# A change to a kernel

A Trainium2 kernel in raw Bass for eight cores. Each change is traced through the code before it is run; then its result is given, and at the end why.

## The inputs

From the reference program:

~~~python
D_MODEL = 1024
BATCH = 1
SEQ = 1024
DEPTH = 2
PLE_DIM = 256
N_MIXERS = 2
HEAD_DIM = 64
N_HEADS = D_MODEL // HEAD_DIM
ATTN_WIDTH = N_HEADS * HEAD_DIM
WIN_DIL = ((128, 1), (512, 4), (2048, 16))
N_GROUPS = len(WIN_DIL)
ROPE_THETA = 10000.0
CONV_WIDTH = 31
CONV_CH = D_MODEL
RMS_EPS = 1e-6
LN_EPS = 1e-5
NEG_INF = -1e30
ATTN_IN_COLS = 3 * N_GROUPS * ATTN_WIDTH + ATTN_WIDTH
CONV_IN_COLS = 3 * CONV_CH
N_ATTN_LAYERS = (DEPTH + 1) // 2
N_CONV_LAYERS = DEPTH // 2
kernel_name = "hybrid_dilated_attn_conformer_trunk"
_drawn_inputs = setup_inputs
def setup_inputs(seed: int = 0) -> dict:
    key = jax.random.key(seed)
    ks = jax.random.split(key, 16)
    nrm = jax.random.normal
    f32 = jnp.float32
    x = nrm(ks[0], (BATCH, SEQ, D_MODEL), f32)
    p = nrm(ks[1], (DEPTH, BATCH, SEQ, PLE_DIM), f32)
    offset = jax.random.randint(ks[2], (BATCH, 1), 0, SEQ, dtype=jnp.int32)
    positions = jnp.arange(SEQ, dtype=jnp.int32)[None, :] + offset
    pre_norm_g = 1.0 + 0.05 * nrm(ks[3], (DEPTH, D_MODEL), f32)
    post_norm_g = 1.0 + 0.05 * nrm(ks[4], (DEPTH, D_MODEL), f32)
    attn_w_in = nrm(ks[5], (N_ATTN_LAYERS, D_MODEL, ATTN_IN_COLS), f32) * D_MODEL ** -0.5
    attn_w_out = nrm(ks[6], (N_ATTN_LAYERS, ATTN_WIDTH, D_MODEL), f32) * ATTN_WIDTH ** -0.5
    conv_w_in = nrm(ks[7], (N_CONV_LAYERS, D_MODEL, CONV_IN_COLS), f32) * D_MODEL ** -0.5
    conv_dw_w = nrm(ks[8], (N_CONV_LAYERS, CONV_WIDTH, CONV_CH), f32) * CONV_WIDTH ** -0.5
    conv_dw_b = 0.02 * nrm(ks[9], (N_CONV_LAYERS, CONV_CH), f32)
    conv_ln_g = 1.0 + 0.05 * nrm(ks[10], (N_CONV_LAYERS, CONV_CH), f32)
    conv_ln_b = 0.02 * nrm(ks[11], (N_CONV_LAYERS, CONV_CH), f32)
    conv_w_out = nrm(ks[12], (N_CONV_LAYERS, CONV_CH, D_MODEL), f32) * CONV_CH ** -0.5
    ple_w_proj = nrm(ks[13], (DEPTH, PLE_DIM, D_MODEL), f32) * PLE_DIM ** -0.5
    ple_w_gate = nrm(ks[14], (DEPTH, D_MODEL, D_MODEL), f32) * D_MODEL ** -0.5
    return {"x": x, "p": p, "positions": positions,
            "pre_norm_g": pre_norm_g, "post_norm_g": post_norm_g,
            "attn_w_in": attn_w_in, "attn_w_out": attn_w_out,
            "conv_w_in": conv_w_in, "conv_dw_w": conv_dw_w, "conv_dw_b": conv_dw_b,
            "conv_ln_g": conv_ln_g, "conv_ln_b": conv_ln_b, "conv_w_out": conv_w_out,
            "ple_w_proj": ple_w_proj, "ple_w_gate": ple_w_gate}
def setup_inputs(seed=0):
    import zlib
    import numpy as np
    out = dict(_drawn_inputs(seed))
    spreads = {}
    factors = {'conv_dw_b': 2.687, 'conv_ln_b': 5.144}
    for name, (base, spread) in spreads.items():
        noise = np.random.default_rng([zlib.crc32(name.encode()), seed]).standard_normal(out[name].shape)
        drawn = base * np.exp(spread * noise) if base else spread * noise
        out[name] = jnp.asarray(drawn.astype(out[name].dtype))
    for name, factor in factors.items():
        out[name] = (out[name] * factor).astype(out[name].dtype)
    return out
~~~

## The kernel

This version passes the check below. Parts that the changes do not touch are left out, as marked.

~~~python
from contextlib import ExitStack
import numpy as np
import concourse.bass as bass
from concourse import mybir
F32 = mybir.dt.float32
F32R = mybir.dt.float32r
I32 = mybir.dt.int32
ACT = mybir.ActivationFunctionType
ALU = mybir.AluOpType
AXX = mybir.AxisListType.X
NCORES = 8
P = 128
SEQ, DM = 1024, 1024
KC = DM // P
OWN = SEQ // NCORES
HALO = 32
NQ = OWN + HALO
RES = 4
NL = SEQ // RES
NQL = NQ // RES
PLE = 256
HD = 64
# ... lines 23 to 29 left out
HALF = 512
L0, L1 = (NQ + 128) // RES, (NQ + 512) // RES
AT0, AT1, ATQ = NL - L0, NL - L1, NL - NQL
NROW = 2 * NQL
NK0 = RES * L0
KX0, KX1, KX2 = 0, NK0, NK0 + L1
NKEY = KX2 + NL
S_AT = HALF - KX2
# ... lines 38 to 45 left out
DEEP = NL // SUB
# ... lines 47 to 58 left out
K2, Q2, K1, Q1, K0, Q0, V0, V1 = range(8)
# ... lines 60 to 63 left out
W_X = [W_MIX + MIX.index(("x", k)) for k in range(KC)]
W_V2 = [W_MIX + MIX.index(("v", k)) for k in range(KC)]
W_OUT = [W_MIX + 2 * KC, 0]
W_GATE = [W_OUT[0] + KC, 0]
W_AB = W_GATE[0] + KC
W_Z = W_AB + 2 * KC
W_OUT[1] = W_Z + KC
W_GATE[1] = W_OUT[1] + KC
NBLK = W_GATE[1] + KC
# ... lines 73 to 79 stand in the diff
    own = sum(j in W_X or j == W_V2[-1] for j in range(PER_HP * HPAIRS, i + 1))
    USED.append(HPAIRS * len(CHUNK_LIST) + 1 + i - PER_HP * HPAIRS - own)
def wait(eng, sem, value):
    if value > 0:
        eng.wait_ge(sem, value)
def f(ap):
    return ap.bitcast(F32)
class Memory:
    def __init__(self, nc, ctx, prefix):
# ... lines 89 to 91 left out
    def ps(self, name, cols=HALF):
# ... lines 93 to 95 left out
def three_passes(pe, out, lhs, rhs, first=True, last=True):
    pe.matmul(out, lhs[0], rhs[0], start=first, stop=False)
    pe.matmul(out, lhs[0], rhs[1], start=False, stop=False)
    return pe.matmul(out, lhs[1], rhs[0], start=False, stop=last)
class Weights:
    def __init__(self, m, stream, tokens):
        self.stream, self.tokens = stream, tokens
        self.raw = [m.sb(f"w_raw{i}", [P, DM]) for i in range(NRAW)]
# ... lines 104 to 107 left out
        self.s_lo = m.sem("w_lo_done")
        self.s_mm = m.sem("products_done")
        self.s_px = m.sem("tokens_mixed")
        self.s_o2 = m.sem("third_group_done")
    def load(self, sp, i):
        before = i - NRAW
        if before in SPLIT:
            sp.wait_ge(self.s_lo, SPLIT.index(before) + 1)
        elif before in W_X:
            sp.wait_ge(self.s_px, RES * (W_X.index(before) + 1))
        elif before == W_V2[-1]:
            sp.wait_ge(self.s_o2, HPAIRS)
        elif before >= 0:
            sp.wait_ge(self.s_mm, USED[before])
        source = self.tokens[W_X.index(i)] if i in W_X else self.stream[i]
        sp.dma_start(self.raw[i % NRAW][:], source).then_inc(self.s_raw[i % NRAW], 16)
    def wait_raw(self, eng, i):
        eng.wait_ge(self.s_raw[i % NRAW], 16 * (i // NRAW + 1))
    def act_hi(self, act, n):
        if n < len(SPLIT):
            self.wait_raw(act, SPLIT[n])
            if n >= NW:
                act.wait_ge(self.s_mm, USED[SPLIT[n - NW]])
            act.activation(self.hi[n % NW][:], self.raw[SPLIT[n] % NRAW][:], ACT.Copy).then_inc(self.s_hi, 1)
    def lo_part(self, eng, n):
        if n < len(SPLIT):
            eng.wait_ge(self.s_hi, n + 1)
            eng.tensor_tensor(self.lo[n % NW][:], self.raw[SPLIT[n] % NRAW][:], f(self.hi[n % NW][:]),
                               ALU.subtract).then_inc(self.s_lo, 1)
    def parts(self, n, k):
        c = slice(k * P, (k + 1) * P)
        return self.hi[n % NW][:, c], self.lo[n % NW][:, c]
    def whole(self, i, k):
        return self.raw[i % NRAW][:, k * P:(k + 1) * P]
# ... lines 142 to 144 left out
OUT_PER_BANK = HALF // NQ
def output_bank(keep, c):
    return keep.bank_p[c // OUT_PER_BANK][:, c % OUT_PER_BANK * NQ:(c % OUT_PER_BANK + 1) * NQ]
QUERIES = (ATQ, (RES, NL), (NQL, 1))
SETS = {
    "2a": (0, (HALF, 1)),
    "2b": (HALF, (HALF, 1)),
    "1a": (AT1, (2, NL), (L1, 1)),
    "1b": (2 * NL + AT1, (2, NL), (L1, 1)),
    "0": (AT0, (RES, NL), (L0, 1)),
    "Q": QUERIES,
}
def attention(nc, a, keep):
# ... lines 158 to 164 stand in the diff
    IN_PART_CHUNKS = [c for c in KEY_CHUNKS if CHUNKS[c][1] != 1]
    NKHI = len(IN_PART_CHUNKS)
    QSTEPS = 5
    NVC, NVCOPY = 1 + RES, 3
    VCOPY = (1, 2, 2, 3, 3)
    ZRING = 4
    own_sizes = [min(P, NOWN - i * P) for i in range(OWN_TILES)]
    with ExitStack() as ctx:
        m = Memory(nc, ctx, "at")
        XSLOTS = 5
        places = m.sb("x_or_values_and_prob", [P, max(XSLOTS * SEQ + RES * P + NL, NVT * P + RES * NKEY + 2 * PTW)])
        x = [places[:, k * SEQ:(k + 1) * SEQ] for k in range(XSLOTS)]
# ... lines 177 to 181 left out
        x += [keep.cos[:], keep.sin[:], deep.rearrange("p a b -> p (a b)")[:, 0:SEQ]]
# ... lines 183 to 190 left out
        for g, n in enumerate((NK0, RES * L1, SEQ)):
            for table, name, shape in ((keys, "keys", [P, n]), (queries, "queries", [P, RES, NROW])):
                table[g] = [m.sb(f"{name}{g}_{part}", shape, F32R) for part in ("hi", "lo")] if g in IN_PARTS else m.sb(f"{name}{g}", shape)
        straight = [rope[:, i * HALF:(i + 1) * HALF] for i in range(2)]
        turned = [rope[:, (2 + i) * HALF:(3 + i) * HALF] for i in range(2)]
        q_turned = rope[:, 4 * HALF:4 * HALF + NQ]
# ... lines 197 to 199 left out
        bias = [m.sb(f"bias{s}", [NROW, 1]) for s in range(RES)]
        den = [m.sb(f"den{s}", [NROW, 1]) for s in range(RES)]
        rstd = m.sb("rstd", [P, SEQ])
        warm = m.sb("warm", [P, 1])
        v_all = m.sb("v_turned_in", [P, NK0 + 2 * NOWN])
        v_group0, v_pair = v_all[:, 0:NK0], v_all[:, NK0:].rearrange("p (r n) -> p r n", r=2)
        at_rstd = XSLOTS * SEQ + RES * P
        select = places[:, XSLOTS * SEQ:at_rstd].rearrange("p (r n) -> p r n", r=RES)
        rstd_c = places[:, at_rstd:at_rstd + NL]
# ... lines 209 to 215 stand in the diff
        halves = [slice(i * HALF, (i + 1) * HALF) for i in range(2)]
        bank_p, bank_s, bank_t, bank_o = keep.bank_p, keep.bank_s, keep.bank_t, keep.bank_o
        s_turn = m.sem("turned")
        s_consts = m.sem("constants_in")
        s_gain = m.sem("gain_in")
        s_rest = m.sem("rest_in")
        s_pos = m.sem("positions_in")
        s_x = [m.sem(f"x_in{k}") for k in range(KC)]
        s_const = m.sem("constants_set")
        s_ident = m.sem("ident_chain")
        s_sq = m.sem("squared")
        s_sum = m.sem("squares_summed")
# ... lines 228 to 265 left out
        EXTRA = {3: bank_s[:, halves[0]], 4: bank_s[:, halves[1]], 5: bank_t[:, halves[0]], 6: bank_t[:, halves[1]], CV + 1: bank_o[:]}
        piece_banks = [bank_t[:, halves[1]], bank_o[:]]
        def bank_of(hp, c):
            if hp == 0 and c in EXTRA:
                return EXTRA[c]
            return bank_p[(NCH * hp + c) % 3]
        def query_part(hp, c):
            return bank_of(hp, c)[:, NQ:2 * NQ]
# ... lines 274 to 277 left out
        px_banks = [(bank_p[0], bank_p[1]), (bank_p[2], bank_o)]
# ... lines 279 to 285 left out
        def chosen(ap, c):
            return cols(ap, *SETS[CHUNKS[c][0]])
        def like(ap, c):
            dims = [n for n, _ in SETS[CHUNKS[c][0]][1:]]
            return ap if len(dims) == 1 else ap.rearrange("p (a b) -> p a b", a=dims[0])
        def like_queries(ap):
            return ap.rearrange("p (a b) -> p a b", a=RES)
        def by_age(ap, c):
            return ap.rearrange("p (s m j) -> p s m j", m=DEEP, j=SUB) if CHUNKS[c][1] == 2 and c in KEY_CHUNKS else like(ap, c)
        def by_sub_residue(ap, c):
            return ap.rearrange("p (s j m) -> p s m j", m=DEEP, j=SUB) if CHUNKS[c][1] == 2 and c in KEY_CHUNKS else like(ap, c)
        TURNS = [("v", j) for j in range(NVC)] + [("p", t) for t in range(RES)]
        def turn_half(hp, what):
            n = len(TURNS) * hp + TURNS.index(what)
            before, (kind, i) = (n - 2) // len(TURNS), TURNS[(n - 2) % len(TURNS)]
            reader = (s_v, NVC * before + i + 1) if kind == "v" else (s_pT, RES * before + i + 1)
            return n % 2 * HALF, reader if n >= 2 else None
        with nc.Block() as block:
            @block.sync
            def _(sp):
# ... lines 306 to 316 stand in the diff
                    sp.dma_start(to, source).then_inc(s_rest, 16)
                for i in range(NRAW, W_OUT[0] + KC):
                    w.load(sp, i)
                sp.wait_ge(s_turn, NKQ * HPAIRS)
                for k in range(2):
                    sp.dma_start(keep.pw0[k][:], a.pw0[:, k, :]).then_inc(keep.s_pw0, 16)
                sp.wait_ge(w.s_mm, USED[W_ZA + HPAIRS - 1])
                sp.dma_start(keep.hq[:], a.xq).then_inc(keep.s_x, 16)
                for i in range(W_GATE[0], W_GATE[0] + KC - 2):
                    w.load(sp, i)
                sp.wait_ge(s_rest, 16 * len(rest))
            @block.tensor
            def _(pe):
                def chunk_read(i):
# ... lines 331 to 337 left out
                    else:
                        pe.wait_ge(s_vT, NVCOPY * h0 + c0 - CV + 1)
                def new_chunk(hp, c):
# ... lines 341 to 348 left out
                    return bank_of(hp, c)
                def project(hp, c):
                    i = PER_HP * hp + CHUNKS[c][2]
                    out = new_chunk(hp, c)
                    if i in SPLIT:
                        n = SPLIT.index(i)
                        pe.wait_ge(w.s_lo, n + 1)
                        for k in range(KC):
                            last = three_passes(pe, like(out[:, 0:SIZES[c]], c), w.parts(n, k), [chosen(part[:, k, :], c) for part in h],
                                                k == 0, k == KC - 1)
                    else:
                        w.wait_raw(pe, i)
                        for k in range(KC):
                            last = pe.matmul(out[:, 0:NQ], w.whole(i, k), keep.hq[:, k, :], start=k == 0, stop=k == KC - 1)
                    last.then_inc(w.s_mm, 1)
# ... lines 364 to 372 left out
                def scores(hp, s):
# ... lines 374 to 376 left out
                    wait(pe, s_mask, n)
                    for g, at, k in ((0, KX0, slice(0, NK0)), (1, KX1, slice(s * L1, (s + 1) * L1)), (2, KX2, slice(s * NL, (s + 1) * NL))):
                        c = S_AT + at
                        out = bank_s[0:NROW, c:c + k.stop - k.start]
                        if g in IN_PARTS:
                            last = three_passes(pe, out, [part[:, s, :] for part in queries[g]], [part[:, k] for part in keys[g]])
# ... lines 383 to 385 left out
                def transpose(hp, s):
                    at, reader = turn_half(hp, ("p", s))
                    pe.wait_ge(s_norm, 4 * hp + s + 1)
                    pe.wait_ge(*reader)
                    square = keep.ident[0:NROW, 0:NROW]
                    for i in range(NTILE):
                        size = min(P, KX2 - i * P)
                        pe.transpose(bank_t[0:size, at + i * NROW:at + (i + 1) * NROW], prob[s][:, i * P:i * P + size], square)
                    for t in range(NPAIR):
                        i = NTILE + t
                        last = pe.transpose(bank_t[:, at + i * NROW:at + (i + 1) * NROW], prob[s][:, KX2 + t * P:KX2 + (t + 1) * P], square)
                    last.then_inc(s_tr, 1)
                def times_v(hp, u):
# ... lines 399 to 401 left out
                    wait(pe, s_o, n)
# ... lines 403 to 405 left out
                    outs = [bank_o[row, 0:2 * NQL].rearrange("p (t n) -> p t n", t=2) for row in heads]
                    for i in range(T0):
                        for e, row in enumerate(heads):
                            at = i * NROW + e * NQL
                            pe.matmul(outs[e], values[:, i, row], probT[:, :, at:at + NQL], start=i == 0, stop=False)
                    jobs = [(T0 + (2 * u + t) * OWN_TILES + i, size, T0 + i, t) for t in range(2) for i, size in enumerate(own_sizes)]
                    for i, (tile, size, c, t) in enumerate(jobs):
                        for e, row in enumerate(heads):
                            at = c * NROW + e * NQL
                            last = pe.matmul(outs[e][:, t, :], values[0:size, tile, row], probT[0:size, t, at:at + NQL],
# ... lines 416 to 421 stand in the diff
                        pe.wait_ge(s_hhi, k + 1)
                        pe.wait_ge(s_hlo, k + 1)
                        for c, half in enumerate(halves):
# ... lines 425 to 437 stand in the diff
                    if piece == 0:
                        pe.wait_ge(s_const, 2)
                        pe.wait_ge(s_tab, 1)
                    wait(pe, s_read, piece - 1)
                    source, _, half = PIECES[piece]
                    for i in range(2):
                        last = pe.matmul(piece_banks[piece % 2][:, i * NL:(i + 1) * NL], select[:, 2 * half + i, :], source, start=True, stop=True)
                    last.then_inc(s_spread, 1)
                def turn_rstd():
# ... lines 447 to 449 left out
                    for i in range(T0):
                        pe.matmul(bank_o[:, i:i + 1], rv_group0[:, i * P:(i + 1) * P], one, start=True, stop=True)
                    for s in range(RES):
                        for i, size in enumerate(own_sizes):
                            n = T0 + s * OWN_TILES + i
                            pe.matmul(bank_o[0:size, n:n + 1], rv_own[:, s, i * P:i * P + size], one, start=True, stop=True)
                        for j in range(SUB):
                            n, row = NVT + s * NPAIR + j // 2, slice(j % 2 * DEEP, (j % 2 + 1) * DEEP)
                            last = pe.matmul(bank_o[row, n:n + 1], cols(rstd[:], s * NL + j, (DEEP, SUB)), one, start=True, stop=True)
                    last.then_inc(s_rturn, 1)
                def project_z(hp):
# ... lines 461 to 465 left out
                    last.then_inc(w.s_mm, 1)
# ... lines 467 to 485 left out
                def third_group(k, part):
                    i = W_V2[k]
                    if part == 0:
# ... lines 489 to 492 left out
                    for hp in range(part * each, (part + 1) * each):
# ... lines 494 to 501 left out
                    if k < KC - 1 and part == 1:
                        last.then_inc(w.s_mm, 1)
                def output(k):
# ... lines 505 to 510 left out
                    last.then_inc(w.s_mm, 1)
                first_keys()
                pe.wait_ge(s_hq, KC)
                for hp in range(HPAIRS):
                    if hp > 0:
                        project(hp, 0)
                        scores(hp - 1, 2)
                        transpose_v(hp - 1, 3)
                        project(hp, 1)
# ... lines 520 to 529 stand in the diff
                        transpose(hp - 1, 2)
# ... lines 531 to 546 stand in the diff
                        times_v(hp - 1, 1)
                    project(hp, CV + 1)
                    scores(hp, 0)
                    transpose_v(hp, 0)
                    project(hp, CV + 2)
                    scores(hp, 1)
                    for j in (1, 2):
                        transpose_v(hp, j)
                    if hp == 0:
# ... lines 556 to 576 left out
                for k in range(KC + 1):
                    for part in range(2):
                        if k < KC:
                            mix(k, 2 * part)
                            mix(k, 2 * part + 1)
                        if k > 0:
                            third_group(k - 1, part)
# ... lines 584 to 586 left out
            def _(act):
# ... lines 588 to 590 left out
                def v_copy(hp, j):
                    c = CV + j
                    source = bank_of(hp, c)[:, 0:SIZES[c]]
                    act.wait_ge(w.s_mm, NCH * hp + c + 1)
                    if j == 0:
                        wait(act, s_vtr, NVC * hp)
                        act.activation(v_group0, source, ACT.Copy).then_inc(s_vT, 1)
                    else:
# ... lines 599 to 602 left out
                        act.activation(v_pair[:, :, NX0:], like(source, c), ACT.Copy).then_inc(s_vT, 1)
# ... lines 604 to 606 left out
                def prob_copy(hp, s):
# ... lines 608 to 610 left out
                    wait(act, s_pv, n // 2)
# ... lines 612 to 618 left out
                        r = NVT + s * NPAIR + t
                        for odd in range(2):
                            rows = slice(odd * DEEP, (odd + 1) * DEEP)
                            source = cols(bank_t[rows, :], at + (NTILE + t) * NROW + 2 * t + odd, (2, NQL), (NQD, SUB))
                            to = deep[rows, NPAIR * s + t, hp * 2 * NQD:(hp + 1) * 2 * NQD].rearrange("p (e n) -> p e n", e=2)
                            last = act.activation(to, source, ACT.Copy, scale=rcol[rows, r:r + 1])
                    last.then_inc(s_pT, 1)
                def mixed_copy(k, s):
                    act.wait_ge(w.s_px, RES * k + s + 1)
# ... lines 628 to 651 stand in the diff
                act.wait_ge(s_chain, ANGLES)
                for i in range(2):
                    last = act.activation(table[i], table[i], ACT.Sin)
                last.then_inc(s_sin, 1)
                w.act_hi(act, 2)
                act.wait_ge(s_hlo, KC)
                act.wait_ge(s_hq, KC)
                for piece, (_, to, half) in enumerate(PIECES):
                    if piece == 4:
                        w.act_hi(act, 3)
                    act.wait_ge(s_spread, piece + 1)
                    act.activation(to[:, halves[half]], piece_banks[piece % 2], ACT.Copy,
                                   scale=keep.consts[:, 1:2] if to is keep.sin else 1.0).then_inc(s_read, 1)
                act.wait_ge(s_read, len(PIECES))
                act.activation(like(rv_group0, CV), chosen(rstd[:], CV), ACT.Copy).then_inc(s_rv0, 1)
                act.activation(rv_own[:, :, NX0:], cols(rstd[:], AT1, (RES, NL), (L1, 1)), ACT.Copy)
                act.wait_ge(s_rv0, 1)
                act.activation(rv_own[:, :, 0:NX0], rv_group0[:, T0 * P:].unsqueeze(1).broadcast_to([P, RES, NX0]), ACT.Copy).then_inc(s_rv, 1)
                for hp in range(HPAIRS + 1):
# ... lines 671 to 677 left out
                    if hp == 1:
                        act.wait_ge(s_rturn, 1)
                        act.activation(rcol[:], bank_o[:, 0:NRC], ACT.Copy).then_inc(s_rcol, 1)
# ... lines 681 to 710 left out
            def _(pool):
                def rotate(hp, j):
                    c, slot = KEY_CHUNKS[j], (NKC * hp + j) % 2
                    pool.wait_ge(s_turn, NKQ * hp + c + 1)
                    wait(pool, s_sc, 4 * hp if j > 0 else max(0, 4 * hp - 2))
                    g, to = CHUNKS[c][1], slice(KPLACE[c], KPLACE[c] + SIZES[c])
                    cos_part, sin_part = straight[slot][:, 0:SIZES[c]], turned[slot][:, 0:SIZES[c]]
                    if g in IN_PARTS:
                        hi, lo = (part[:, to] for part in keys[g])
# ... lines 720 to 726 left out
                pool.memset(keep.ones[:], 1.0).then_inc(s_const, 1)
                pool.memset(keep.ident[:], 0.0).then_inc(s_ident, 1)
                pool.wait_ge(s_ident, 1)
                pool.affine_select(out=keep.ident[:], in_=keep.ident[:], compare_op=ALU.not_equal, fill=1.0,
                                   base=0, pattern=[[-1, P]], channel_multiplier=1).then_inc(s_ident, 1)
                pool.wait_ge(s_ident, 2)
                pool.tensor_copy(select.rearrange("p r (g i) -> p r g i", g=4),
                                 keep.ident.rearrange("p (r i) -> p r i", r=RES).unsqueeze(2).broadcast_to([P, RES, 4, 32])).then_inc(s_const, 1)
                pool.wait_ge(s_gain, 16)
                for k in range(KC):
# ... lines 737 to 744 stand in the diff
                    if now and before:
                        w.lo_part(pool, n + 2)
                    if now:
                        for j in range(NKC):
                            if j == 2:
                                w.lo_part(pool, n + 3)
                            if j == 4:
                                w.lo_part(pool, n + 4)
                            rotate(hp, j)
                        for i in range(5, 7):
                            w.lo_part(pool, n + i)
            @block.vector
            def _(dve):
                def turn(hp, c):
                    n = SIZES[c]
                    src = bank_of(hp, c)
                    dve.wait_ge(w.s_mm, NCH * hp + c + 1)
                    if c in KEY_CHUNKS:
                        j = NKC * hp + KEY_CHUNKS.index(c)
                        cos_part, sin_part = straight[j % 2], turned[j % 2]
                        wait(dve, s_rot, j - 1)
                    else:
                        cos_part, sin_part = query_part(hp, c), q_turned
                        wait(dve, s_qhi, qstep(hp, c))
                    cos, sin = (by_age(t[:, SETS[CHUNKS[c][0]][0]:][:, 0:n], c) if CHUNKS[c][1] == 2 and c in KEY_CHUNKS else chosen(t[:], c)
# ... lines 770 to 775 left out
                def rotate_queries(hp, c):
                    dve.wait_ge(s_turn, NKQ * hp + c + 1)
                    wait(dve, s_sc, 4 * hp)
# ... lines 779 to 783 left out
                    for e in range(2):
                        at, mine = slice(e * NQL, (e + 1) * NQL), keep.consts[:, 5 + e:6 + e]
                        to = queries[g][0] if g in IN_PARTS else queries[g]
                        last = dve.tensor_scalar(to[:, :, at], like(q_straight, c), mine, None, ALU.mult)
                    if g in IN_PARTS:
                        last.then_inc(s_qhi, 1)
                        dve.wait_ge(s_qhi, n + 2)
                        for e in range(2):
                            at, mine = slice(e * NQL, (e + 1) * NQL), keep.consts[:, 5 + e:6 + e]
                            last = dve.scalar_tensor_tensor(queries[g][1][:, :, at], like(q_straight, c), mine, f(queries[g][0][:, :, at]),
                                                            ALU.mult, ALU.subtract)
                    last.then_inc(s_rotq, 1)
                def norm_z(hp):
                    dve.wait_ge(w.s_mm, USED[W_ZA + hp])
                    wait(dve, s_ez, hp - ZRING + 1)
                    dve.tensor_tensor(like_queries(z_norm[hp % ZRING][:]), like_queries(z_bank(hp)[:, 0:NQ]), cols(rstd[:], *QUERIES), ALU.mult).then_inc(s_zn, 1)
                def v_read(hp, j):
                    at = turn_half(hp, ("v", j))[0]
                    dve.wait_ge(s_vtr, NVC * hp + j + 1)
                    wait(dve, s_pv, 2 * hp)
# ... lines 804 to 810 left out
                def mask_and_max(hp, s):
                    n = 4 * hp + s
                    dve.wait_ge(s_sc, n + 1)
                    wait(dve, s_tr, n - 3)
# ... lines 815 to 825 left out
                def near_copy(hp, u):
                    dve.wait_ge(s_pv, 2 * hp + u + 1)
                    dve.tensor_copy(keep.g[:, hp, 2 * u * NQL:2 * (u + 1) * NQL], bank_o[:, 0:2 * NQL]).then_inc(s_o, 1)
                def mixed_copy(k, s):
                    dve.wait_ge(w.s_px, RES * k + s + 1)
                    wait(dve, w.s_mm, USED[W_V2[k - 2]] if k >= 2 else 0)
# ... lines 832 to 839 left out
                def link(op, behind=1):
                    links[0] += 1
                    op.then_inc(s_chain, 1)
                    dve.wait_ge(s_chain, links[0] - behind)
                w.lo_part(dve, 0)
                dve.wait_ge(s_gain, 16)
                def low_part(k):
                    gain = chan[:, PRE0, k:k + 1]
                    dve.wait_ge(s_hhi, k + 1)
# ... lines 849 to 864 stand in the diff
                    low_part(3 + n)
                    for i in range(2):
                        link(dve.scalar_tensor_tensor(table[i], turns[i], -part, angle if n == 0 else table[i], ALU.mult, ALU.add))
                for i in range(2):
                    link(dve.tensor_scalar(table[i], table[i], float(i * np.pi / 2), PI_IN, ALU.add, ALU.min))
                low_part(6)
                for i in range(2):
                    link(dve.tensor_scalar(table[i], table[i], -PI_IN, None, ALU.max))
                low_part(7)
# ... lines 874 to 949 left out
def tail(nc, a, keep):
# ... lines 951 to 953 left out
    with ExitStack() as ctx:
# ... lines 955 to 961 left out
        squares = m.sb("squares", [P, KC, NQ])
        rstd = m.sb("rstd", [P, NQ])
# ... lines 964 to 973 left out
        ring = [bank[:, half * HALF:(half + 1) * HALF] for bank in (keep.bank_s, keep.bank_t) for half in range(2)]
        bank_post, bank_pre, bank_mean, bank_var = keep.bank_o, *keep.bank_p
# ... lines 976 to 980 left out
        s_sq = [m.sem(f"y_squared{l}") for l in range(2)]
# ... lines 982 to 1028 left out
        def product(*job):
            if job[0] == "pp":
                return s_ppmm[job[1]], job[2] + 1
            return w.s_mm, count[job]
# ... lines 1033 to 1051 left out
        with nc.Block() as block:
            @block.sync
            def _(sp):
                for i in range(W_GATE[0] + KC - 2, W_GATE[0] + KC):
                    w.load(sp, i)
                sp.dma_start(pw1[:], a.pw1).then_inc(s_pw1, 16)
                sp.dma_start(p_in[1][:], a.p1).then_inc(s_pw1, 16)
                for i in range(W_GATE[0] + KC, NBLK):
                    w.load(sp, i)
                for c in range(KC):
                    sp.wait_ge(s_x2[1], c + 1)
                    sp.dma_start(a.out[c * P:(c + 1) * P, :], result[:, c, :]).then_inc(s_out, 16)
                sp.wait_ge(s_out, 16 * KC)
            @block.tensor
            def _(pe):
# ... lines 1067 to 1071 left out
                def multiply(blk, job, n, moving):
# ... lines 1073 to 1076 left out
                    last.then_inc(w.s_mm, 1)
                def multiply_two(blks, two, n, moving, ready):
# ... lines 1079 to 1081 left out
                    for k in range(KC):
                        pe.wait_ge(*ready(k))
                        for blk, out in zip(blks, outs):
                            last = pe.matmul(out[:, 0:n], w.whole(blk, k), moving[:, k, :], start=k == 0, stop=k == KC - 1)
                            if k == KC - 1:
                                last.then_inc(w.s_mm, 1)
# ... lines 1088 to 1095 left out
                def add_squares(l, n):
                    c = SQUARES_ORDER[l][n]
                    pe.wait_ge(s_sq[l], n + 1)
                    pe.matmul(bank_post[:, 0:N[l]], keep.ones[:], squares[:, c, 0:N[l]], start=n == 0, stop=n == KC - 1).then_inc(s_ssq[l], 1)
                def add_x2_squares(c):
                    pe.wait_ge(s_psq, c + 1)
                    pe.matmul(bank_pre[:, 0:NQ], keep.ones[:], squares[:, c, :], start=c == 0, stop=c == KC - 1).then_inc(s_pssq, 1)
                def add_mean(c):
                    pe.wait_ge(s_cv, c + 1)
                    pe.matmul(bank_mean[:, 0:OWN], keep.ones[:], cv[:, c, :], start=c == 0, stop=c == KC - 1).then_inc(s_mean, 1)
                def add_variance(half):
                    pe.wait_ge(s_csq, half + 1)
                    for c in range(KC)[halves[half]]:
                        last = pe.matmul(bank_var[:, 0:OWN], keep.ones[:], cvsq[:, c, :], start=c == 0, stop=c == KC - 1)
# ... lines 1110 to 1162 left out
            def _(act):
                warms = [0]
                def load_table(func):
                    wait(act, s_warm, warms[0])
                    warms[0] += 1
                    act.activation(warm[:], warm[:], func).then_inc(s_warm, 1)
                def y_square(l, c):
# ... lines 1170 to 1172 left out
                    if c < DVE_NORM:
                        act.wait_ge(s_y[l], c + 1)
                        act.activation(squares[:, c, 0:n], y[:, c, 0:n], ACT.Square).then_inc(s_sq[l], 1)
                    else:
                        source = y_source(l, c)
                        act.wait_ge(*product("out", l, KC - 1 if l == 0 else c))
                        act.activation(squares[:, c, 0:n], source, ACT.Square).then_inc(s_sq[l], 1)
                        act.activation(y[:, c, 0:n], source, ACT.Copy, scale=chan[:, (POST0, POST1)[l], c:c + 1]).then_inc(s_yact[l], 1)
                def post_std(l):
                    n = N[l]
                    act.wait_ge(s_ssq[l], KC)
                    act.activation(rstd[:, 0:n], bank_post[:, 0:n], ACT.Sqrt, scale=1.0 / DM, bias=keep.consts[:, 3:4]).then_inc(s_std[l], 1)
# ... lines 1185 to 1192 left out
                def square_x2(c):
                    act.wait_ge(s_x2[0], c + 1)
                    act.wait_ge(s_ssq[0], KC)
                    act.activation(squares[:, c, :], x2[:, c, :], ACT.Square).then_inc(s_psq, 1)
                def taps(c):
                    q = c % 2
                    act.wait_ge(s_u, c + 1)
                    wait(act, s_cv, c - 1)
# ... lines 1201 to 1230 left out
                act.activation(rstd[:], bank_pre[:, 0:NQ], ACT.Sqrt, scale=1.0 / DM, bias=keep.consts[:, 3:4]).then_inc(s_pstd, 1)
# ... lines 1232 to 1234 left out
                for c in range(KC + 1):
                    if c < KC:
                        act.wait_ge(*product("b", 1, c))
                        wait(act, s_u, c - 1)
# ... lines 1239 to 1248 left out
                for i, half in enumerate(halves):
                    act.wait_ge(s_cen, i + 1)
                    act.activation(cvsq[:, half, :], cv[:, half, :], ACT.Square).then_inc(s_csq, 1)
                act.wait_ge(s_var, 2)
                act.activation(rstd[:, 0:OWN], bank_var[:, 0:OWN], ACT.Sqrt, scale=1.0 / DM, bias=keep.consts[:, 4:5]).then_inc(s_lstd, 1)
# ... lines 1254 to 1271 left out
            def _(pool):
                def post_norm(l):
# ... lines 1274 to 1279 left out
                    for c in range(DVE_NORM, KC):
                        pool.tensor_tensor(y[:, c, 0:n], y[:, c, 0:n], rstd[:, 0:n], ALU.mult).then_inc(s_pnormed[l], 1)
# ... lines 1282 to 1298 left out
            def _(dve):
# ... lines 1300 to 1302 left out
                def post_norm(l):
                    n = N[l]
                    dve.wait_ge(s_std[l], 1)
                    dve.reciprocal(rstd[:, 0:n], rstd[:, 0:n]).then_inc(s_rstd[l], 1)
# ... lines 1307 to 1311 left out
                    for c in range(DVE_NORM + 1):
                        if c < DVE_NORM:
                            dve.scalar_tensor_tensor(y[:, c, 0:n], y[:, c, 0:n], chan[:, (POST0, POST1)[l], c:c + 1], rstd[:, 0:n],
# ... lines 1315 to 1337 left out
                dve.reciprocal(rstd[:], rstd[:]).then_inc(s_prstd, 1)
                dve.wait_ge(s_prstd, 1)
                dve.tensor_scalar(rstd[:, 0:HALO], rstd[:, 0:HALO], keep.consts[:, 2:3], None, ALU.mult).then_inc(s_prstd, 1)
                dve.wait_ge(s_prstd, 2)
                for c in range(KC):
                    dve.scalar_tensor_tensor(y[:, c, :], x2[:, c, :], chan[:, PRE1, c:c + 1], rstd[:], ALU.mult, ALU.mult).then_inc(s_h, 1)
# ... lines 1344 to 1358 left out
                for c in range(KC):
# ... lines 1360 to 1363 left out
                    for n, k in enumerate(range(NA[c], TAPS)):
                        dst, src, wk = dacc[q][n % 2], u[q][:, 2 + k:2 + k + OWN], chan[:, DWW + k, c:c + 1]
                        if n == 0:
                            wait(dve, s_cv, c - 1)
# ... lines 1368 to 1386 left out
                dve.reciprocal(rstd[:, 0:OWN], rstd[:, 0:OWN]).then_inc(s_lrstd, 1)
                dve.wait_ge(s_lrstd, 1)
                for c in range(0, KC, 2):
                    two = slice(c, c + 2)
                    dve.tensor_tensor(cv[:, two, :], cv[:, two, :], rstd[:, 0:OWN].unsqueeze(1).broadcast_to([P, 2, OWN]), ALU.mult).then_inc(s_ln, 1)
# ... lines 1392 to 1402 left out
def build(nc, a):
    with ExitStack() as ctx:
        keep = Tensors()
        m = Memory(nc, ctx, "all")
        keep.w = Weights(m, a.w, a.xt)
        keep.g = m.sb("gated", [P, KC, NQ])
        keep.ident = m.sb("ident", [P, P])
        keep.ones = m.sb("ones", [P, P])
        keep.consts = m.sb("consts", [P, NCONST])
        keep.hq = m.sb("h_queries", [P, KC, NQ])
        keep.cos = m.sb("cos", [P, SEQ])
        keep.sin = m.sb("sin", [P, SEQ])
        keep.pw0 = keep.cos, keep.sin
        keep.s_pw0 = m.sem("pp_weights0_in")
        keep.s_x = m.sem("x_in")
        keep.chan = m.sb("chan", [P, NCHAN, KC])
        keep.p_in0 = m.sb("p_in0", [P, 2, NQ])
        keep.bank_p = [m.ps(f"bank_p{i}") for i in range(3)]
        keep.bank_s = m.ps("bank_s", 2 * HALF)
        keep.bank_t = m.ps("bank_t", 2 * HALF)
        keep.bank_o = m.ps("bank_o")
        with ExitStack() as inner:
            m = Memory(nc, inner, "layer0")
            keep.h = [m.sb(f"h_{n}", [P, KC, SEQ], F32R) for n in ("hi", "lo")]
            keep.mask0 = m.sb("mask0", [NROW, (2 * RES - 1) * L0])
            keep.mask12 = m.sb("mask12", [NROW, L1 + NL])
# ... lines 1429 to 1432 left out
def score_mask(core):
    start = OWN * (core + 1) - SEQ
    own = RES * np.arange(NL)
    tq = own[ATQ:]
    by_sub = np.arange(NL).reshape(DEEP, SUB).T.reshape(-1)
# ... lines 1438 to 1443 left out
def constants(core):
    c = np.zeros((P, NCONST), np.float32)
    part = np.arange(P) % HD
    c[:, 0] = np.float32(1.0) / (np.float32(THETA) ** (2 * (part % 32) / HD).astype(np.float32))
    c[:, 1] = np.where(np.arange(P) < HD, 1.0, -1.0)
    c[:, 5] = part < 32
    c[:, 6] = part >= 32
# ... lines 1451 to 1454 left out
def weight_stream(attn_w_in, attn_w_out, conv_w_in, conv_w_out, ple_w_gate):
# ... lines 1456 to 1460 left out
    for hp in range(HPAIRS):
        for kind, which in ((0, (Q0, Q1, Q2)), (1, (K0, K1, K2)), (2, (V0, V1))):
# ... lines 1463 to 1475 left out
    for c in range(KC):
        for i, part in ((W_AB + 2 * c, 1), (W_AB + 2 * c + 1, 0), (W_Z + c, 2)):
            blocks[i] = block(conv_w_in[0], part * DM + c * P)
    return np.ascontiguousarray(np.stack(blocks))
def kernel(x, p, positions, pre_norm_g, post_norm_g, attn_w_in, attn_w_out, conv_w_in, conv_dw_w, conv_dw_b,
# ... lines 1481 to 1491 left out
    order, order_q = by_residue(SEQ), by_residue(NQ)
    xT = np.concatenate([np.zeros((DM, SEQ - OWN), np.float32), x[0].T], axis=1)
    pos = np.concatenate([np.zeros(SEQ - OWN, np.int32), positions[0]])
# ... lines 1495 to 1497 left out
    for core in range(NCORES):
        lo, hi = OWN * core, OWN * core + SEQ
# ... lines 1500 to 1504 left out
        in_maps.append({
            "w": stream, "pw0": pw[0], "pw1": pw[1], "chan": chan, "consts": constants(core), "mask0": mask0, "mask12": mask12,
            "pos": np.ascontiguousarray(pos[lo:hi][order].reshape(RES, NL)),
# ... lines 1508 to 1516 left out
    a.w, a.chan, a.consts, a.pos = dram("w"), dram("chan"), dram("consts"), dram("pos")
# ... lines 1518 to 1523 left out
~~~

## The check

Each version is built for the chip and then run in the instruction-level simulator with its race detector on. The run must end, and the outputs must be finite and agree with the reference within bounds. A version can fail by a data race, a semaphore race, a deadlock, NaN or inf, wrong values, a read of memory that it has not written, or a refusal by the build. The simulator fills memory that was never written with NaN and refuses most reads of bytes that still belong to an earlier tile.

## Change 1, to the kernel above

~~~diff
--- before.py
+++ after.py
@@ -73,7 +73,7 @@
 SPLIT = [PER_HP * hp + b for hp in range(HPAIRS) for b in (K2, K1, K0, V0, V1)]
 PER_HP_SPLIT = len(SPLIT) // HPAIRS
 NRAW, NW = 8, 3
-CHUNK_LIST = [("2a", 2, K2), ("2b", 2, K2), ("Q", 2, Q2), ("1a", 1, K1), ("1b", 1, K1), ("Q", 1, Q1), ("0", 0, K0), ("Q", 0, Q0),
+CHUNK_LIST = [("2a", 2, K2), ("2b", 2, K2), ("1a", 1, K1), ("1b", 1, K1), ("Q", 2, Q2), ("Q", 1, Q1), ("0", 0, K0), ("Q", 0, Q0),
               ("0", 0, V0), ("1a", 1, V1), ("1b", 1, V1)]
 USED = [hp * len(CHUNK_LIST) + 1 + max(c for c, chunk in enumerate(CHUNK_LIST) if chunk[2] == b) for hp in range(HPAIRS) for b in range(PER_HP)]
 for i in range(PER_HP * HPAIRS, NBLK):
@@ -158,7 +158,7 @@
     w, h = keep.w, keep.h
     CHUNKS = CHUNK_LIST
     SIZES = [int(np.prod([n for n, _ in SETS[s][1:]])) for s, _, _ in CHUNKS]
-    KPLACE = [0, HALF, None, 0, 2 * L1, None, 0, None]
+    KPLACE = [0, HALF, 0, 2 * L1, None, None, 0, None]
     NKQ, CV, NCH = 8, 8, len(CHUNKS)
     KEY_CHUNKS = [c for c in range(NKQ) if CHUNKS[c][0] != "Q"]
     NKC = len(KEY_CHUNKS)
@@ -209,7 +209,7 @@
         table = [v_all[:, i * NL:(i + 1) * NL] for i in range(2)]
         angle, pos_i = turned[0][:, 0:NL], turned[0][:, NL:2 * NL].bitcast(I32)
         turns = [turned[1][:, i * NL:(i + 1) * NL] for i in range(2)]
-        squares = [rstd[:], keep.g.rearrange("p k n -> p (k n)")[:, 0:SEQ]]
+        squares = [rstd[:], keep.g.rearrange("p k n -> p (k n)")[:, 0:SEQ], w.raw[V1][:]]
         ANGLES = 2 + 2 * 8
         PIECES = [(table[1], keep.cos, 0), (table[0], keep.sin, 0), (table[1], keep.cos, 1), (table[0], keep.sin, 1), (rstd_c, rstd, 0), (rstd_c, rstd, 1)]
         chan = keep.chan
@@ -306,11 +306,17 @@
                 w.load(sp, 0)
                 sp.dma_start(chan[:, PRE0, :], a.chan[:, PRE0, :]).then_inc(s_gain, 16)
                 for k in range(KC):
-                    if k == KC - 2:
+                    if k == 2:
                         w.load(sp, K1)
                     sp.dma_start(x[k], a.xk[k * P:(k + 1) * P, :]).then_inc(s_x[k], 16)
-                for i in (Q2, K0, Q1, V0, Q0, V1):
+                    if k == 2:
+                        sp.dma_start(keep.consts[:], a.consts).then_inc(s_consts, 16)
+                        for r in range(RES):
+                            sp.dma_start(pos_i[32 * r:32 * r + 32, :], a.pos[r, :].partition_broadcast(32)).then_inc(s_pos, 16)
+                for i in (Q2, K0, Q1, V0, Q0):
                     w.load(sp, i)
+                sp.wait_ge(s_sum, KC - 2)
+                w.load(sp, V1)
                 rest = [(keep.mask0[:], a.mask0), (keep.mask12[:], a.mask12), (chan[:, PRE0 + 1:, :], a.chan[:, PRE0 + 1:, :]),
                         (keep.p_in0[:], a.p0)]
                 for to, source in rest:
@@ -416,6 +422,14 @@
                                              start=False, stop=i == len(jobs) - 1)
                     last.then_inc(s_pv, 1)
                 def first_keys():
+                    def second_group(k):
+                        if k == 0:
+                            pe.wait_ge(w.s_lo, 2)
+                        for c in (2, 3):
+                            last = three_passes(pe, like(bank_of(0, c)[:, 0:SIZES[c]], c), w.parts(1, k), [chosen(part[:, k, :], c) for part in h],
+                                                k == 0, k == KC - 1)
+                            if k == KC - 1:
+                                last.then_inc(w.s_mm, 1)
                     pe.wait_ge(w.s_lo, 1)
                     pe.wait_ge(s_const, 1)
                     for k in range(KC):
@@ -425,13 +439,18 @@
                             last = three_passes(pe, bank_of(0, c)[:], w.parts(0, k), [part[:, k, half] for part in h], k == 0, k == KC - 1)
                             if k == KC - 1:
                                 last.then_inc(w.s_mm, 1)
-                        if k > 0:
-                            sum_squares(k - 1)
-                    sum_squares(KC - 1)
+                        if k > 1:
+                            sum_squares(k - 2)
+                        if k % 2 == 1 and k < KC - 1:
+                            second_group(k // 2)
+                    for k in range(KC - 2, KC):
+                        sum_squares(k)
+                    for k in range(KC // 2 - 1, KC):
+                        second_group(k)
                 def sum_squares(k):
                     pe.wait_ge(s_sq, k + 1)
                     for r in range(RES):
-                        last = pe.matmul(bank_o[32 * r:32 * r + 32, 0:NL], keep.ones[:, 0:32], squares[k % 2][:, r * NL:(r + 1) * NL],
+                        last = pe.matmul(bank_o[32 * r:32 * r + 32, 0:NL], keep.ones[:, 0:32], squares[k % 3][:, r * NL:(r + 1) * NL],
                                          start=k == 0, stop=k == KC - 1)
                     last.then_inc(s_sum, 1)
                 def spread(piece):
@@ -520,10 +539,10 @@
                         scores(hp - 1, 3)
                         transpose_v(hp - 1, 4)
                         project(hp, 2)
+                        transpose(hp - 1, 0)
                         project(hp, 3)
-                        transpose(hp - 1, 0)
+                        transpose(hp - 1, 1)
                         project(hp, 4)
-                        transpose(hp - 1, 1)
                         project(hp, 5)
                         times_v(hp - 1, 0)
                         project(hp, 6)
@@ -531,16 +550,15 @@
                         project(hp, 7)
                         transpose(hp - 1, 3)
                     else:
-                        project(hp, 2)
                         spread(0)
                         spread(1)
-                        project(hp, 3)
+                        project(hp, 4)
                         spread(2)
                         spread(3)
-                        project(hp, 4)
+                        project(hp, 5)
                         spread(4)
                         spread(5)
-                        for c in range(5, CV):
+                        for c in range(6, CV):
                             project(hp, c)
                     project(hp, CV)
                     if hp > 0:
@@ -628,24 +646,21 @@
                     wait(act, w.s_mm, USED[W_V2[k - 2]] if k >= 2 else 0)
                     act.activation(mixed_to(k, s, 0), mixed_from(px_banks[(RES * k + s) % 2][0]), ACT.Copy,
                                    scale=chan[:, PRE0, k:k + 1]).then_inc(s_pxa, 1)
-                act.dma_start(keep.consts[:], a.consts).then_inc(s_consts, 16)
-                for r in range(RES):
-                    act.dma_start(pos_i[32 * r:32 * r + 32, :], a.pos[r, :].partition_broadcast(32)).then_inc(s_pos, 16)
                 act.wait_ge(s_const, 1)
                 act.activation(warm[:], keep.ones[:, 0:1], ACT.Sqrt)
                 w.act_hi(act, 0)
                 act.wait_ge(s_gain, 16)
                 LAG = 2
                 for k in range(KC + LAG):
-                    if k == KC - 1:
+                    if k == 2:
                         w.act_hi(act, 1)
                     if k < KC:
                         act.wait_ge(s_x[k], 16)
                         act.activation(h[0][:, k, :], x[k], ACT.Copy, scale=chan[:, PRE0, k:k + 1]).then_inc(s_hhi, 1)
                     if k >= LAG:
                         i = k - LAG
-                        wait(act, s_sum, i - 1)
-                        act.activation(squares[i % 2], x[i], ACT.Square).then_inc(s_sq, 1)
+                        wait(act, s_sum, i - 2)
+                        act.activation(squares[i % 3], x[i], ACT.Square).then_inc(s_sq, 1)
                 act.wait_ge(s_consts, 16)
                 act.wait_ge(s_sum, KC)
                 act.activation(rstd_c, bank_o[:, 0:NL], ACT.Sqrt, scale=1.0 / DM, bias=keep.consts[:, 3:4]).then_inc(s_std, 1)
@@ -737,8 +752,10 @@
                     pool.wait_ge(s_x[k], 16)
                     pool.tensor_scalar(keep.hq[:, k, :].rearrange("p (r n) -> p r n", r=RES), cols(x[k], *QUERIES), chan[:, PRE0, k:k + 1],
                                        None, ALU.mult).then_inc(s_hq, 1)
-                for n in (1, 2):
-                    w.lo_part(pool, n)
+                    if k == 1:
+                        pool.wait_ge(w.s_lo, 1)
+                        w.lo_part(pool, 1)
+                w.lo_part(pool, 2)
                 for hp in range(HPAIRS + 1):
                     now, before = hp < HPAIRS, hp > 0
                     n = PER_HP_SPLIT * hp
@@ -849,16 +866,16 @@
                     dve.scalar_tensor_tensor(h[1][:, k, :], x[k], gain, f(h[0][:, k, :]), ALU.mult, ALU.subtract).then_inc(s_hlo, 1)
                 links = [0]
                 low_part(0)
+                low_part(1)
+                low_part(2)
                 dve.wait_ge(s_pos, 16 * RES)
                 dve.wait_ge(s_consts, 16)
                 link(dve.tensor_copy(angle, pos_i[:]), 0)
                 link(dve.tensor_scalar(angle, angle, keep.consts[:, 0:1], None, ALU.mult), 0)
-                low_part(1)
                 for i in range(2):
                     link(dve.tensor_scalar(turns[i], angle, 1.0 / TWO_PI, 0.25 * i, ALU.mult, ALU.add))
                 for i in range(2):
                     link(dve.tensor_scalar(turns[i], turns[i], ROUND, None, ALU.add))
-                low_part(2)
                 for i in range(2):
                     link(dve.tensor_scalar(turns[i], turns[i], ROUND, None, ALU.subtract))
                 for n, part in enumerate((PI_A, PI_B, PI_C)):
~~~

### Trace

1. The hunks, in order.
 - `CHUNK_LIST`: the query chunk of group 2 moves from index 2 to 4; 1a and 1b become 2 and 3. `USED` follows.
 - `KPLACE` is permuted.
 - `squares` gains a third slot, `w.raw[V1]`, raw slot 7.
 - sync queue: K1 loads at k == 2, consts and positions move here from the ACT queue, and V1's load waits for `s_sum >= KC - 2`.
 - tensor: `second_group` interleaves chunks 2 and 3 with the first keys; `squares[k % 3]`.
 - tensor main loop: transposes move; for hp 0 projections 2 and 3 are dropped.
 - ACT: DMAs removed, `act_hi(1)` at k == 2, square wait `i - 2`, modulus 3.
 - Pool: `lo_part(1)` inside the hq loop after `s_lo >= 1`.
 - DVE: `low_part(1)` and `low_part(2)` come earlier.

2. Chunk order against the tables. K2..V1 are 0..7: K2=0, Q2=1, K1=2, Q1=3, K0=4, Q0=5, V0=6, V1=7. `KPLACE` new: 2a 0, 2b HALF, 1a 0, 1b 2*L1, Q None, Q None, 0 at 0, Q None. This matches. `KEY_CHUNKS` becomes [0,1,2,3,6], formerly [0,1,3,4,6]; five entries, order 2a,2b,1a,1b,0 unchanged. `rotate(hp, j)` in Pool indexes by j with `s_turn` at `NKQ*hp + c + 1`, so it follows c. `USED` for hp 0: K2 gives 2, K1 gives 4, Q2 gives 5, Q1 6, K0 7, Q0 8, V0 9, V1 11.

3. Raw slot order. `load(i)` waits on `before = i - 8`. Loads for hp 1 go in order 8.., and slot 1 (Q2) now waits `s_mm >= USED[1] = 5`, all reached in tensor order. The PE never needs a load to be issued behind a later need: for hp 1, load 9 (Q2) waits for hp 0's chunk 4, and load 10 (K1) waits for `s_lo`, index 2. Both arrive without hp 1 work. `SPLIT` order stays K2,K1,K0,V0,V1.

4. Does the DVE order agree with banks? For hp 0, `EXTRA` names chunks 3, 4, 5, 6 and CV+1. Chunk 2 uses `bank_p[2]`, chunk 3 `bank_s` first half, chunks 0, 1 use `bank_p[0]`, `bank_p[1]`. During the first loop `bank_o` holds the square sums. So chunks 0–3 occupy four distinct banks, and none is `bank_o`. Chunk 4 takes `bank_s` second half, 5 `bank_t` first half, 6 `bank_t` second half. `piece_banks` are `bank_t` second half and `bank_o`, and chunk 6 is still projected after `spread(5)`, as before; the reader wait for chunk 6 lies in the unprinted part of `new_chunk`. Formerly the queue was spread(4), spread(5), then chunks 5, 6, 7, so chunk 6 followed spread(5) then too. Chunk 4 and 5 are on neither piece bank.

5. `query_part(hp, c)` takes columns NQ:2*NQ of the chunk's own bank. NQ is 160, so columns 160:320; chunks that are Q have 160 columns. Now chunk 4 instead of 2 for group 2, in `bank_s` second half for hp 0. Formerly chunk 2 in `bank_p[2]`, and chunk 5 was always a Q. For hp > 0 `bank_p[(11*hp + c) % 3]`, so a chunk's bank is reused three chunks later; the reader rule in `chunk_read`/`new_chunk` is on unprinted lines keyed by c. Does `chunk_read` carry a constant for the old order? The printed tail only shows the V branch; the key and query branches are not shown, and `s_rotq`/`qstep` use is unprinted.

6. `qstep(hp, c)`, QSTEPS = 5: its definition is not printed. `wait(dve, s_qhi, qstep(hp, c))` with `n + 2` in `rotate_queries` implies counts by group. `IN_PARTS` and the order of queries 2, 1, 0 are unchanged, so step counts remain. The DVE loop over turns is unprinted and presumably iterates c; the verdict rests on printed counts, and those agree.

7. PSUM accumulation. Chunk 2's group stays open across other matmuls in other banks; start is at k == 0 with bank-wide clearing only of its own bank. For the Trainium skill's PSUM page, two open groups conflict only in one bank and quadrant; `bank_o`, `bank_p[0..2]` and `bank_s` half are distinct 2 KiB banks (HALF is 512 fp32). Closed. Square sums: `start` at k == 0, one group per 32 rows in its own quadrant, NL = 256 columns; unchanged.

8. `second_group` schedule: k odd and < 7 gives k = 1, 3, 5, calling 0, 1, 2. Then `range(3, 8)` calls 3..7. All eight covered once. `s_hhi`/`s_hlo >= k + 1` waits in the main loop cover channels 0..2 by then; 3..7 follow k = 7's waits. `s_mm` increments: chunks 0, 1 at k = 7 give 1, 2; chunks 2, 3 give 3, 4. `w.parts(1, k)` is SPLIT[1] = K1. `s_lo >= 2` at k == 1.

9. `s_lo` is incremented by DVE for n = 0 and Pool for n = 1; is the order fixed? Pool now waits `s_lo >= 1` before `lo_part(1)`, and the DVE's `lo_part(0)` is the only earlier increment. n = 2 from Pool follows n = 1 on its in-order queue, so 2 then 3. Closed by the added wait.

10. Deadlock check around K1. Pool at k = 1 waits `s_hi >= 2`. ACT issues `act_hi(1)` at k = 2, after `h[0]` for k = 0, 1, needing K1's raw load. Sync loads K1 before x[2]; no wait (before < 0). The DVE's `lo_part(0)` needs `s_hi >= 1`, given early. `wait(act, s_sum, i - 2)`: i = 3 needs `s_sum >= 1` at ACT k = 5. PE reaches `sum_squares(0)` at its k = 2, needing `s_hhi >= 3`, `s_hlo >= 3`, and `second_group(0)` needing `s_lo >= 2`. DVE gives `low_part(2)` before waiting for positions. ACT k = 2 done before. For i = 7 the wait is `s_sum >= 5`, i.e. PE `sum_squares(4)` at k = 6, needing `s_hhi >= 7`, ACT trip 6, before trip 9. `s_hlo >= 7` needs `low_part(6)`, in DVE order after positions, with no ACT dependency but `s_hhi`. Trip 8: i = 6, `s_sum >= 4` at PE k = 5. No cycle.

11. `squares[i % 3]`, slot reuse: square i overwrites square i - 3, read by sum i - 3; `s_sum >= i - 2` is exactly that. Slot 2 is `w.raw[7]`, used for i = 2 and 5. Last read is sum 5, giving `s_sum = 6 = KC - 2`. The sync queue waits `s_sum >= 6` before V1's load. Closed. Width DM = 1024 equals SEQ; dtype F32 as printed default.

12. Is `w.raw[7]` first touched by anything else? Raw slot 7 is V1's only. But x has eight places; `x += [keep.cos, keep.sin, deep]`, separate. Slot 0 `rstd`: squares 0, 3, 6 now; slot 1 `keep.g`: 1, 4, 7. `rstd` is written by pieces 4, 5 after `s_sum >= KC`.

13. Does the sync wait stall something the sums need? Loads before it are unblocked; positions, consts, x are all ahead. The sums need nothing after V1's load. Position writes go to `turned[0]` columns, whose first users come later; `pos_i` is in `rope`, and nothing printed writes it before. `keep.consts` is waited by `s_consts >= 16` in ACT and DVE. The `s_consts` and `s_pos` counts keep one issuing queue each, and waits take the full 64, so partial arrival is harmless.

14. DVE `link` waits: `links[0] - behind`; moving `low_part` calls out changes only their neighbours. The second `link(..., 0)` waits its own completion, so the `turns` ops read a landed `angle`. For ROUND ops, behind=1: op 3 (turns[0]) issued, wait 2; op 4, wait 3; op 5 reads turns[0] (count 3). After op 5 wait 4, then op 6 reads turns[1]. Subtract: op 7 reads op 5; wait after op 6 gave 5. Safe without `low_part(2)` between.

15. Main-loop transposes for hp > 0: `transpose(hp-1, 0)` now before `project(3)`, and `transpose(1)` before `project(4)`. Each waits `s_norm >= 4*(hp-1)+s+1` and the turn-half reader. Does `s_norm` need DVE work behind a later PE product? DVE's interleaving of `turn` with mask and norm is on unprinted lines. With scores(hp-1, 3) issued earlier by PE and products up to chunk 2 done, step 0's normalisation could lie in DVE after turn(hp, 2) at most for safety; an unseen line decides that. For `turn_half`, n = 9*hp + 5 + s: reader of n - 2 is v3 for s = 0, v4 for s = 1, p0 for s = 2; `transpose_v(hp-1, 4)` precedes, so the order of n is preserved.

16. `rotate` waits `s_sc` at `4*hp` for j > 0 and `4*hp - 2` for j = 0; scores(hp-1, 2) and 3 come after project(0) and (1), unchanged. `wait(dve, s_rot, j - 1)` frees slots alternately with the same j order. Query chunk 4's `rotate_queries` waits `s_sc >= 4*hp`, met by then, and the Q chunks are still before scores(hp, 0).

17. Forecast. The riskiest new access is the squares in raw slot 7, closed by `sp.wait_ge(s_sum, KC - 2)`. The remaining exposure is the unprinted DVE order against the moved transposes and bank readers. No printed line fails, so a pass is expected.

Verdict before the run: it passes the check (chance of passing: 77 in 100).

### Result

The version passed the check. It also gave the right result on a Trainium2 chip.

## Why change 1 passed

A near version failed with a semaphore race:

~~~text
SemaphoreRace: Pool (I-4567) increments semaphore 109:all_w_lo_done from 1 to 2 and is not ordered after PE (I-271)'s wait for it >= 1, which can be met by DVE (I-4870) (incremented it to 1) and also by this update: on hardware the wait may pass after either.
~~~

From that version to this one (the hunks that bear on the fault; 7 others are left out):

~~~diff
--- before.py
+++ after.py
@@ -750,4 +754,5 @@
                                        None, ALU.mult).then_inc(s_hq, 1)
                     if k == 1:
+                        pool.wait_ge(w.s_lo, 1)
                         w.lo_part(pool, 1)
                 w.lo_part(pool, 2)
~~~

The near version broke on the shared count `w.s_lo`. Two engines raise it: DVE through `w.lo_part(dve, 0)` and Pool through `w.lo_part(pool, 1)`. PE opens with `pe.wait_ge(w.s_lo, 1)` and then reads `lo[0]`, which DVE writes.

In the original kernel, ACT gave `act_hi(1)` at k == 7, after square 4 had waited for `s_sum >= 3`. PE raises `s_sum` only after its own `s_lo` wait, so Pool's increment came behind that wait.

With `act_hi(1)` at k == 2 no `s_sum` wait precedes it, and without the added line Pool's `lo_part(1)` itself waits only for `s_hi >= 2`. In the near version Pool could therefore raise the count first, and PE could pass while `lo[0]` was unfinished. The message names Pool's step from 1 to 2, DVE's step to 1 and PE's wait for `>= 1`; the only printed PE wait that asks for 1 is the one opening `first_keys`.

`pool.wait_ge(w.s_lo, 1)` puts Pool behind DVE's increment, so a count of 1 means DVE. The rule comes from the message: a wait must not be one that either of two unordered increments can meet without the other. Elsewhere in change 1, `second_group` waits for this count to reach 2, which Pool's step now gives after DVE's; no other printed hunk raises it.

The borrowed `w.raw[V1]` holds too: square 5 is its last use, and V1's load waits for `s_sum >= 6`.

The trace in hindsight. The forecast was right, and step 9 decided it: it found both increments and the added wait.

False steps:
- Step 5, "`s_rotq`/`qstep` use is unprinted": `wait(dve, s_qhi, qstep(hp, c))` and `last.then_inc(s_rotq, 1)` are printed. The definition of `qstep` and any wait on `s_rotq` are left out.
- Step 11, "dtype F32 as printed default": the body of `Memory` is left out.
- Step 12, "Raw slot 7 is V1's only": `self.raw[i % NRAW]` gives it to every later block with `i % 8 == 7`. V1 is only its first load.
- Step 13, "waits take the full 64": 64 is for `s_pos`; `s_consts` waits for 16.

Steps 5, 6 and 15 rested on left-out bank readers, `qstep` and the DVE order. The passing run settles those doubts for the simulator, and the chip gave the right result as well. Step 17 named raw slot 7 as riskiest, while the near run broke at the count of step 9.

To carry over. When work that raises a shared semaphore is moved earlier, check which indirect wait used to hold that increment behind another engine's smaller wait, and whether an explicit wait now replaces it.
